# A change to a kernel

A Trainium2 kernel in raw Bass. Each change is traced through the code before it is run; then its result is given, and at the end why.

## The inputs

From the reference program:

~~~python
D_MODEL = 1024
BATCH = 1
SEQ = 256
DEPTH = 1
ATTN_HEADS = 8
HEAD_DIM = 64
ATTN_W = ATTN_HEADS * HEAD_DIM
MOBA_BLOCK = 256
MOBA_TOPK = 3
Q_CHUNK = 64
POOL_GROUPS = 4
POOL_GROUP_W = 128
POOL_W = POOL_GROUPS * POOL_GROUP_W
POOL_WINDOWS = (2, 4, 8, 16)
NUM_BUCKETS = 32
MAX_DISTANCE = 128
D_FF = 2816
CONV_W = 3
EPS = 1e-6
IN_W = 3 * ATTN_W + POOL_W + 2 * D_MODEL
DEPTH_2 = 2
N_MIXERS = 2
A_Q_HEADS = D_MODEL // HEAD_DIM
A_KV_HEADS = A_Q_HEADS // 4
A_GROUP = A_Q_HEADS // A_KV_HEADS
WINDOW = 128
B_HEADS = D_MODEL // HEAD_DIM
BLOCK = 128
REL_BUCKETS = 32
REL_MAX_DIST = 128
FORGET_BIAS_INIT = 2.0
N_A_LAYERS = (DEPTH_2 + 1) // 2
N_B_LAYERS = DEPTH_2 // 2
A_IN = (A_Q_HEADS + 2 * A_KV_HEADS) * HEAD_DIM
B_IN = 3 * B_HEADS * HEAD_DIM + B_HEADS
_drawn_inputs = setup_inputs
def setup_inputs(seed=0):
    out = dict(first_inputs(seed))
    for name, value in second_inputs(seed + 1).items():
        if name != "x":
            out[name + "_2"] = value
    return out
def setup_inputs(seed=0):
    import zlib
    import numpy as np
    out = dict(_drawn_inputs(seed))
    spreads = {}
    factors = {'ada_b': 3.575,
     'norm1_g': 8.0,
     'q_norm_g': 8.0,
     'k_norm_g': 8.0,
     'rel_bias': 8.0,
     'pool_scale': 8.0,
     'w_branch_attn': 6.409,
     'norm2_g': 8.0,
     'conv_b': 8.0,
     'norm_g_2': 7.436,
     'swa_q_g_2': 8.0,
     'swa_k_g_2': 8.0,
     'swa_sink_2': 64.0,
     'fox_b_f_2': 28.769,
     'fox_q_g_2': 8.0,
     'fox_k_g_2': 8.0}
    for name, (base, spread) in spreads.items():
        noise = np.random.default_rng([zlib.crc32(name.encode()), seed]).standard_normal(out[name].shape)
        drawn = base * np.exp(spread * noise) if base else spread * noise
        out[name] = __import__('jax').numpy.asarray(drawn.astype(out[name].dtype))
    for name, factor in factors.items():
        out[name] = (out[name] * factor).astype(out[name].dtype)
    return out
~~~

## The kernel

This version passes the check below. Parts that the changes do not touch are left out, as marked.

~~~python
from contextlib import ExitStack
import numpy as np
import concourse.bass as bass
from concourse import mybir
F32 = mybir.dt.float32
F32R = mybir.dt.float32r
BF16 = mybir.dt.bfloat16
ALU = mybir.AluOpType
ACT = mybir.ActivationFunctionType
P = 128
D = 1024
T = 256
KD = D // P
FF = 2816
HD = 64
UNIT = 2048
CW = 256
NBUF = 3
PRO_PE = [0, 2]
PRO_DVE = [1, 3, 4, 5, 6, 7]
PRO = len(PRO_PE)
FIT = FF // CW
PAIRS = (FIT - 1) // 2
EPS = 1e-6
NEG = -1e30
LOWEST = -3e38
KINDS = ["moba", "conv", "ffn", "swa", "ffn", "ffn", "fox", "ffn"]
NUNITS = {"moba": 24, "conv": 3 * FIT, "ffn": 3 * FIT, "swa": 10, "fox": 16}
N_ADA = [16, 12, 12, 12, 12, 12, 12, 0]
W0 = [sum(NUNITS[k] for k in KINDS[:s]) for s in range(len(KINDS) + 1)]
A0 = [len(PRO_DVE) + sum(N_ADA[:s]) for s in range(len(KINDS) + 1)]
FFN_NO = [sum(k in ("conv", "ffn") for k in KINDS[:s]) for s in range(len(KINDS))]
HEADS = {"moba": 8, "swa": 16, "fox": 16}
HEAD0 = [sum(HEADS.get(k, 0) for k in KINDS[:s]) for s in range(len(KINDS))]
QK_UNITS = {"moba": [0, 1, 2, 3], "swa": [0, 2, 3, 4, 5], "fox": list(range(8))}
QK0 = [sum(len(QK_UNITS.get(k, [])) for k in KINDS[:s]) for s in range(len(KINDS))]
V_UNITS = {"moba": [4, 5], "swa": [1], "fox": [8, 9, 10, 11]}
V0 = [sum(len(V_UNITS.get(k, [])) for k in KINDS[:s]) for s in range(len(KINDS))]
# ... lines 39 to 48 stand in the diff
def taken_by_dve(n):
    return n - taken_by_pe(n)
C_ADAB, C_N1, C_N2, C_NG2 = 0, 64, 72, 80
C_ADAB2, C_CONVB, C_PSCALE, C_GAIN = (128, 256), 200, 244, 248
C_CONVW = (328, 384, 428)
K_IDENT, K_HEADS, K_TRI, K_MASK, K_DUP, K_INV, K_END = 0, 128, 256, 384, 640, 896, 960
WINDOWS = (2, 4, 8, 16)
ROWS_LOADED = 23 * 16
SMALL_LOADED = 9 * 16
def at(base, i=None, per=0):
    return base if i is None else i * per + base
def build(nc, a, consts, buckets, out):
    ctx = ExitStack()
    with ctx:
        def sb(name, shape, dt=F32):
            return ctx.enter_context(nc.sbuf_tensor(name, shape, dt))
        def sem(name):
            return ctx.enter_context(nc.semaphore(name))
        raw = sb("raw", [P, NBUF, UNIT])
        hi = sb("hi", [P, NBUF, UNIT], F32R)
        lo = sb("lo", [P, NBUF, UNIT], F32R)
        ada = sb("ada", [P, 2, KD, CW])
        ada_sum = sb("ada_sum", [P, 2, CW])
        xT = sb("xT", [P, KD, T])
        h_hi = sb("h_hi", [P, KD, T], F32R)
        h_lo = sb("h_lo", [P, KD, T], F32R)
        QT = sb("QT", [P, 8, T])
        KT = sb("KT", [P, 8, T])
        V = sb("V", [P, 2, D])
        o_hi = sb("o_hi", [P, 8, T], F32R)
        o_lo = sb("o_lo", [P, 8, T], F32R)
# ... lines 80 to 93 left out
        c_act = sb("c_act", [P, 16])
# ... lines 95 to 107 left out
        banks = [ctx.enter_context(nc.psum_tensor(f"bank{b}", [P, 512], F32)) for b in range(8)]
        A, G, M, S = banks[0:4], banks[4:6], banks[6], banks[7]
# ... lines 110 to 127 left out
        ada_full = [sem(f"ada_full{n}") for n in range(2)]
# ... lines 129 to 140 left out
        ada_direct = sem("ada_direct")
# ... lines 142 to 176 left out
        def ada_source(s, b):
            if s == 0:
                return ada_1[:, :, 2 * D + CW * b:2 * D + CW * (b + 1)]
            l, stage = divmod(s - 1, 3)
# ... lines 181 to 185 left out
        def unit_source(s, m):
            kind = KINDS[s]
            if kind == "moba":
# ... lines 189 to 191 left out
                if m < 20:
                    w = a["w_branch_attn"][0] if m % 2 == 0 else a["w_branch_pool"][0]
                    half = (m - 16) // 2
                    return all_rows(w)[:, :, 512 * half:512 * (half + 1)], 4
                return all_rows(a["w_out"][0])[:, :, CW * (m - 20):CW * (m - 19)], KD
            if kind == "swa":
# ... lines 198 to 212 left out
        def _(sp):
# ... lines 214 to 220 left out
            def load_ada(s, b, i=None):
                old = A0[s] + b - 2
                if old in DIRECT_UNITS:
                    sp.wait_ge(ada_direct, taken_by_pe(old) + 1)
# ... lines 225 to 227 left out
                slot = (A0[s] + b) % 2
                sp.dma_start(ada[:, slot, :, :], ada_source(s, n)).then_inc(ada_full[slot], 16)
# ... lines 230 to 232 left out
            for r in range(8):
# ... lines 234 to 240 left out
                else:
# ... lines 242 to 244 left out
                    sp.dma_start(ada[:, n % 2, :, :], src).then_inc(ada_full[n % 2], 16)
            for s, kind in enumerate(KINDS):
                if kind in HEADS:
                    after = ADA_AFTER[kind]
                    b = 0
                    for m in range(NUNITS[kind]):
                        load(W0[s] + m, *unit_source(s, m))
                        while b < N_ADA[s] and (m >= 2 * b if b < 2 else after[b - 2] + NBUF <= m):
                            load_ada(s, b)
                            b += 1
                    late = list(range(b, N_ADA[s]))
                else:
# ... lines 257 to 264 left out
                    for b in range(2 if N_ADA[s] else 0):
                        load_ada(s, b)
                    with sp.Fori(0, PAIRS) as i:
                        for e in range(2):
# ... lines 269 to 272 left out
                            if N_ADA[s]:
# ... lines 274 to 282 left out
        def _(pool):
# ... lines 284 to 313 left out
        def _(act):
# ... lines 315 to 320 left out
            def split_through(s, u):
                nonlocal next_hi
                while next_hi <= W0[s] + u and next_hi < W0[-1]:
                    split_hi(next_hi)
                    next_hi += 1
# ... lines 326 to 395 left out
            def exps(s, h):
# ... lines 397 to 401 left out
                if KINDS[s] == "swa":
                    ins = nc.scalar.activation(st[:, 6:8], st[:, 6:8], ACT.Exp)
                ins.then_inc(exp_done, 1)
            def pt_copy(s, h):
# ... lines 406 to 410 left out
                if KINDS[s] != "fox":
# ... lines 412 to 427 left out
            nc.scalar.activation(c_act[:, :], S[:, 0:16], ACT.Silu).then_inc(c_done, 1)
# ... lines 429 to 444 left out
            for s, kind in enumerate(KINDS):
                base = W0[s]
                norm_stats(s)
                split_through(0, 1)
# ... lines 449 to 458 left out
                elif kind == "moba":
                    for u in range(4):
                        split_through(s, u + 2)
# ... lines 462 to 466 left out
                    split_through(s, 6)
# ... lines 468 to 471 left out
                    for t in range(HEADS[kind] + 4):
                        attention_step(s, t)
                        if t == 2:
                            split_through(s, 7)
                            v_copy(s, 1)
                        if t in (4, 6):
                            split_through(s, 8 + (t - 4) // 2)
# ... lines 479 to 481 left out
                    for r in range(8):
                        split_through(s, 10 + r)
                        act.wait_ge(unit_done, base + 9 + r)
                        dst = (TB[:, 8 + 2 * r:10 + 2 * r, :] if r < 4 else
                               (QT if r < 6 else KT)[:, 4 + 2 * (r % 2):6 + 2 * (r % 2), :])
                        nc.scalar.activation(dst.rearrange("p a b -> p (a b)"), G[r % 2][:, :],
                                             ACT.Sigmoid).then_inc(sig_ready, 1)
                        if r == 5:
                            for g in range(4):
                                act.wait_ge(pw_done, g // 2 * 2 + 2)
                                nc.scalar.activation(sq[:, g, :], A[g // 2][:, T * (g % 2):T * (g % 2 + 1)], ACT.Copy,
                                                     scale=cols[:, C_PSCALE + g:C_PSCALE + g + 1]).then_inc(ps_ready, 1)
                    split_through(s, NUNITS[kind] + 1)
                elif kind == "swa":
                    split_through(s, 2)
                    q_square(s, 0)
                    split_through(s, 3)
                    q_std(s, 0)
                    v_copy(s, 0)
                    split_through(s, 4)
                    q_copy(s, 0)
                    q_square(s, 2)
                    for q, u in enumerate(QK_UNITS[kind]):
                        if u >= 3:
                            split_through(s, u + 2)
                            q_std(s, q - 1)
                            if u >= 4:
                                q_copy(s, u - 2)
                            if u == 5:
                                for n in range(2):
                                    act.wait_ge(dup_done, n + 1)
                                    nc.scalar.activation(KT[:, 4 + 2 * n:6 + 2 * n, :].rearrange("p a b -> p (a b)"),
                                                         A[2 * n][:, :], ACT.Copy).then_inc(dup_ready, 1)
                            q_square(s, u)
                    q_copy(s, 4)
                    q_std(s, 4)
# ... lines 518 to 524 stand in the diff
                    for u in range(8):
                        split_through(s, u + 2)
                        if u:
                            q_std(s, u - 1)
                        if u >= 2:
                            q_copy(s, u - 2)
                        if u == 1:
                            act.wait_ge(fz_ready, 2)
                            nc.scalar.activation(fz[:, 2, :], fz[:, 1, :], ACT.Exp).then_inc(f_exp, 1)
                            act.wait_ge(f_exp, 1)
                            nc.scalar.activation(fz[:, 3, :], fz[:, 2, :], ACT.Ln, bias=ones[:, 0:1]).then_inc(f_ln, 1)
                        q_square(s, u)
                    split_through(s, 10)
                    q_std(s, 7)
                    q_copy(s, 6)
                    v_copy(s, 0)
                    q_copy(s, 7)
                    for t in range(HEADS[kind] + 4):
# ... lines 543 to 549 stand in the diff
        def _(dve):
            pool_steps = 0
            def split_lo(w, i=None):
                dve.wait_ge(hi_ready, at(w + 1, i, 6))
                nc.vector.tensor_tensor(lo[:, split_of(w), :], raw[:, raw_of(w), :],
                                        hi[:, split_of(w), :].bitcast(F32), ALU.subtract).then_inc(lo_ready, 1)
            def ada_unit(s, b, i=None):
                ada_sum_of(A0[s] + b, 0 if s == 0 else 8, i)
            def ada_sum_of(n, c, i=None):
                slot, m = n % 2, taken_by_dve(n)
                dve.wait_ge(ada_full[slot], at(16 * (n // 2 + 1), i, 16))
                if m >= 2:
                    dve.wait_ge(ada_used, at(m - 1, i, 2))
                acc = ada_sum[:, m % 2, :]
                nc.vector.tensor_scalar(acc, ada[:, slot, 0, :], c_act[:, c:c + 1], None, ALU.mult).then_inc(ada_step, 1)
                for k in range(1, KD):
                    dve.wait_ge(ada_step, at(7 * m + k, i, 14))
                    nc.vector.scalar_tensor_tensor(acc, in0=ada[:, slot, k, :], scalar=c_act[:, c + k:c + k + 1],
                                                   in1=acc, op0=ALU.mult, op1=ALU.add
                                                   ).then_inc(ada_step if k < KD - 1 else ada_ready, 1)
            next_lo = 0
            def split_through(s, u):
                nonlocal next_lo
                while next_lo <= W0[s] + u:
                    split_lo(next_lo)
                    for b, m in enumerate(ADA_AFTER[KINDS[s]]):
                        if m == next_lo - W0[s] and b not in DIRECT[KINDS[s]]:
                            ada_unit(s, b)
                    next_lo += 1
            def mod_columns(s):
                par = s % 2
                if s == 0:
                    dve.wait_ge(pro_done, PRO)
                    dve.wait_ge(ada_used, len(PRO_DVE))
                    nc.vector.tensor_tensor(modc[:, 0, 0:16], M[:, 0:16], cols[:, 0:16], ALU.add).then_inc(mod_ready, 1)
                    dve.wait_ge(mod_ready, 1)
                    gain = C_N1
                elif s == 1:
                    dve.wait_ge(ada_used, taken_by_dve(A0[1]))
                    dve.wait_ge(ada_direct, taken_by_pe(A0[1]))
                    nc.vector.tensor_tensor(gate0[:, :], M[:, 0:8], cols[:, 16:24], ALU.add)
                    nc.vector.tensor_tensor(modc[:, 1, :], M[:, 8:32], cols[:, 24:48], ALU.add).then_inc(mod_ready, 1)
                    dve.wait_ge(mod_ready, 3)
                    gain = C_N2
                else:
                    l, stage = divmod(s - 2, 3)
                    first = C_ADAB2[l] + 24 * stage
                    dve.wait_ge(ada_used, taken_by_dve(A0[s]))
                    dve.wait_ge(ada_direct, taken_by_pe(A0[s]))
                    nc.vector.tensor_tensor(modc[:, par, :], M[:, 0:24], cols[:, first:first + 24], ALU.add).then_inc(mod_ready, 1)
# ... lines 600 to 625 left out
            def ffn_step(s, j, i=None):
# ... lines 627 to 629 left out
                if KINDS[s] == "conv":
                    def taps(q0):
                        dve.wait_ge(cv_ready, at(4 * j + q0 + 2, i, 8))
                        for back, c0, ready in ((1, C_CONVW[1], tap_done), (2, C_CONVW[0], conv_done)):
                            for q in (q0, q0 + 1):
                                tile = 2 * j + q % 2 + (FF // P) * (q // 2)
                                col = cols[:, c0 + tile:c0 + tile + 1] if i is None else cols[:, bass.ds(i * 4 + c0 + tile, 1)]
# ... lines 637 to 662 left out
                if N_ADA[s]:
# ... lines 664 to 670 left out
            def q_norm(s, u):
# ... lines 672 to 674 left out
                is_q, n = {"moba": (u < 2, u % 2), "swa": (u >= 2, u - 2 if u >= 2 else 0),
                           "fox": (u % 2 == 0, u // 2)}[kind]
                gain = C_GAIN + {"moba": 0, "swa": 2, "fox": 4}[kind] + (0 if is_q else 1)
# ... lines 678 to 680 left out
                if is_q and kind != "fox":
# ... lines 682 to 684 left out
            def max_of(s, h):
# ... lines 686 to 690 left out
                if kind == "fox":
# ... lines 692 to 700 left out
                least = sink[:, h:h + 1] if kind == "swa" else LOWEST
# ... lines 702 to 709 left out
                if kind == "swa":
# ... lines 711 to 714 left out
            def normalise(s, h):
# ... lines 716 to 718 left out
                if KINDS[s] == "swa":
# ... lines 720 to 722 left out
                dve.wait_ge(den_ready, n + 1 + (h + 1 if KINDS[s] == "swa" else 16 if KINDS[s] == "fox" else 0))
# ... lines 724 to 738 left out
            def out_units(s):
                kind = KINDS[s]
                for o in range(4):
                    u = OUT_UNITS[kind] + o
                    split_through(s, u + 1)
# ... lines 744 to 746 left out
                split_through(s, NUNITS[kind] + 1)
# ... lines 748 to 752 left out
            def pool_branch(g):
# ... lines 754 to 757 left out
                while shift < w:
# ... lines 759 to 768 left out
            def merge(half, splits):
                base = W0[0]
                flat = lambda ap: ap.rearrange("p a b -> p (a b)")
                pair = (2 * half, 2 * half + 1)
                ma = lambda n: work[:, 1024 * (n % 2):1024 * (n % 2) + 512]
                mb = lambda n: work[:, 1024 * (n % 2) + 512:1024 * (n % 2 + 1)]
                dve.wait_ge(unit_done, base + 17 + 2 * half)
                if half:
# ... lines 777 to 780 left out
                split_through(0, splits)
                dve.wait_ge(unit_done, base + 18 + 2 * half)
# ... lines 783 to 817 left out
            for n in range(3, len(PRO_DVE)):
                ada_sum_of(n, 0)
            dve.wait_ge(f_hi_done, 1)
            nc.vector.tensor_tensor(f_lo[:, :, :], f_w[:, :, :], f_hi[:, :, :].bitcast(F32), ALU.subtract).then_inc(f_lo_done, 1)
            for s, kind in enumerate(KINDS):
                base = W0[s]
                norm_stats(s)
                if s == 0:
                    mod_columns(0)
                    split_through(0, 1)
                norm_apply(s)
                if kind in ("conv", "ffn"):
                    turns = PAIRS - (s == len(KINDS) - 1)
                    if N_ADA[s]:
                        ada_unit(s, 0)
                    ffn_step(s, 0)
                    with dve.Fori(0, turns) as i:
                        ffn_step(s, 1, i)
                        ffn_step(s, 2, i)
                    for j in range(1 + 2 * turns, FIT):
                        ffn_step(s, j)
                    next_lo = W0[s + 1] + 2
                    for n in range(KD):
                        if n in (0, 2, 4):
                            dve.wait_ge(acc_done, 3 * FFN_NO[s] + n // 2 + 1)
                        if n == 6:
                            dve.wait_ge(unit_done, W0[s + 1])
                        residual(s, n, A[n // 2][:, T * (n % 2):T * (n % 2 + 1)])
                elif kind == "moba":
                    for u in range(4):
                        split_through(s, u + 2)
# ... lines 849 to 859 stand in the diff
                            split_through(s, 8 + (t - 5) // 2)
                    dve.wait_ge(p_ready, 2)
                    for r in range(8):
                        split_through(s, 10 + r)
                        if r < 4:
                            pool_branch(r)
                        if r == 6:
                            pm = sq[:, :, :].rearrange("p a b -> p (a b)")
                            ph = o_hi[:, 4:8, :].rearrange("p a b -> p (a b)")
                            pl = o_lo[:, 4:8, :].rearrange("p a b -> p (a b)")
                            dve.wait_ge(ps_ready, 4)
                            nc.vector.tensor_copy(ph, pm).then_inc(phi_done, 1)
                            dve.wait_ge(phi_done, 1)
                            nc.vector.tensor_tensor(pl, pm, ph.bitcast(F32), ALU.subtract).then_inc(pool_split, 1)
                    split_through(s, 18)
                    dve.wait_ge(sig_ready, 8)
                    merge(0, 19)
                    split_through(s, 20)
                    merge(1, 21)
                    mod_columns(1)
                    out_units(s)
                elif kind == "swa":
                    for q, u in enumerate(QK_UNITS[kind]):
                        split_through(s, u + 2)
                        q_reciprocal(s, u)
                        if q:
                            q_norm(s, QK_UNITS[kind][q - 1])
                    q_norm(s, 5)
# ... lines 888 to 894 stand in the diff
                    for u in range(8):
                        split_through(s, u + 2)
                        if u == 1:
                            dve.wait_ge(fl_done, 1)
                            nc.vector.tensor_tensor(fz[:, 0, :], A[0][:, 0:32], fb[:, :, :].rearrange("p a b -> p (a b)"),
                                                    ALU.add).then_inc(fz_ready, 1)
                            dve.wait_ge(fz_ready, 1)
                            nc.vector.scalar_tensor_tensor(fz[:, 1, :], in0=fz[:, 0, :], scalar=-1.0, in1=fz[:, 0, :],
                                                           op0=ALU.mult, op1=ALU.min).then_inc(fz_ready, 1)
                            dve.wait_ge(f_ln, 1)
                            nc.vector.scalar_tensor_tensor(fz[:, 4, :], in0=fz[:, 0, :], scalar=0.0, in1=fz[:, 3, :],
                                                           op0=ALU.min, op1=ALU.subtract).then_inc(lf_ready, 1)
                        if u == 3:
                            dve.wait_ge(cum_done, 1)
                            nc.vector.tensor_copy(Fq[:, :, :].rearrange("p a b -> p (a b)"), A[0][:, 64:96]).then_inc(fq_ready, 1)
                        if u == 5:
                            dve.wait_ge(ft_done, 1)
                            nc.vector.tensor_scalar(nFT[:, :], A[0][0:16, 128:128 + T], -1.0, None, ALU.mult).then_inc(nft_ready, 1)
                        q_reciprocal(s, u)
                        if u:
                            q_norm(s, u - 1)
                    split_through(s, 10)
                    q_norm(s, 7)
# ... lines 918 to 924 stand in the diff
                    mod_columns(s + 1)
            for b in range(4):
                dve.wait_ge(y_turned, b + 1)
                nc.vector.tensor_copy(V[:, b // 2, 512 * (b % 2):512 * (b % 2 + 1)], (G[0], G[1], M, S)[b][:, :]).then_inc(y_ready, 1)
        @block.tensor
        def _(pe):
            mm = nc.tensor.matmul
            def product(outp, wh, wl, xh, xl, start, stop):
                mm(outp, wh, xh, start=start, stop=False, skip_group_check=True)
                mm(outp, wh, xl, start=False, stop=False, skip_group_check=True)
                return mm(outp, wl, xh, start=False, stop=stop, skip_group_check=True)
            def unit_of(w, tiles):
                s = split_of(w)
                cut = lambda ap: ap[:, s, :].rearrange("p (k n) -> p k n", k=tiles)
                return cut(hi), cut(lo)
            def half(w, bank, n, xh=h_hi, xl=h_lo, last=True):
                if n == 0:
                    pe.wait_ge(lo_ready, w + 1)
                wh, wl = unit_of(w, KD)
                for k in range(KD):
                    ins = product(bank[:, T * n:T * (n + 1)], wh[:, k, P * n:P * (n + 1)], wl[:, k, P * n:P * (n + 1)],
                                  xh[:, k, :], xl[:, k, :], k == 0, k == KD - 1)
                if n == 1:
                    ins.then_inc(unit_done, 1)
            def unit(w, bank, i=None, **kw):
                pe.wait_ge(lo_ready, at(w + 1, i, 6))
                wh, wl = unit_of(w, KD)
                for n in range(2):
                    for k in range(KD):
                        ins = product(bank[:, T * n:T * (n + 1)], wh[:, k, P * n:P * (n + 1)],
                                      wl[:, k, P * n:P * (n + 1)], h_hi[:, k, :], h_lo[:, k, :], k == 0, k == KD - 1)
                ins.then_inc(unit_done, 1)
            def first_unit(s, bank):
                w = W0[s]
                pe.wait_ge(lo_ready, w + 1)
                wh, wl = unit_of(w, KD)
                for k in range(KD):
                    pe.wait_ge(h_ready, KD * s + k + 1)
                    for n in range(2):
                        ins = product(bank[:, T * n:T * (n + 1)], wh[:, k, P * n:P * (n + 1)],
                                      wl[:, k, P * n:P * (n + 1)], h_hi[:, k, :], h_lo[:, k, :],
                                      k == 0 and n == 0, k == KD - 1)
                ins.then_inc(unit_done, 1)
            def v_half(w, bank, n):
                if n == 0:
                    pe.wait_ge(lo_ready, w + 1)
                wh, wl = unit_of(w, KD)
                for k in range(KD):
                    ins = product(bank[:, CW * n:CW * (n + 1)], h_hi[:, k, P * n:P * (n + 1)],
                                  h_lo[:, k, P * n:P * (n + 1)], wh[:, k, :], wl[:, k, :], k == 0, k == KD - 1)
                if n == 1:
                    ins.then_inc(unit_done, 1)
            def ada_reduce(s, b, i=None):
                if b == 0:
# ... lines 979 to 989 stand in the diff
                        ins = mm(M[:, col + c:col + c + 1], w[:, k, P * c:P * (c + 1)], c_act[:, c0 + k:c0 + k + 1],
                                 start=k == 0, stop=k == KD - 1)
                return ins
            def sum_partitions(n, col, i=None):
                m = taken_by_dve(n)
                pe.wait_ge(ada_ready, at(m + 1, i, 2))
                for c in range(2):
                    dst = M[:, col + c:col + c + 1] if i is None else M[:, bass.ds(i * 4 + col + c, 1)]
                    ins = mm(dst, ada_sum[:, m % 2, P * c:P * (c + 1)], ones[:, 0:1], start=True, stop=True)
                ins.then_inc(ada_used, 1)
            def norm(s):
                for k in range(KD):
                    pe.wait_ge(sq_ready, KD * s + k + 1)
                    ins = mm(S[:, 0:T], ones[:, :], sq[:, k % 4, :], start=k == 0, stop=k == KD - 1)
                    if k < KD - 1:
                        ins.then_inc(sq_used, 1)
                ins.then_inc(stats_done, 1)
            def down(w, step, order, i=None):
                pe.wait_ge(lo_ready, at(w + 1, i, 6))
                wh, wl = unit_of(w, 2)
                last = order == "tiles first"
                for n, k in ([(n, k) for n in range(KD) for k in range(2)] if last else
                             [(n, k) for k in range(2) for n in range(KD)]):
                    ins = product(A[n // 2][:, T * (n % 2):T * (n % 2 + 1)], wh[:, k, P * n:P * (n + 1)],
                                  wl[:, k, P * n:P * (n + 1)], hid_hi[:, step % 2, k, :], hid_lo[:, step % 2, k, :],
                                  False, last and k == 1)
                    if last and k == 1 and n in (1, 3, 5):
                        ins.then_inc(acc_done, 1)
                ins.then_inc(unit_done, 1)
            def ffn(s):
                base, f, conv = W0[s], FFN_NO[s], KINDS[s] == "conv"
                for b in range(4):
                    mm(A[b][:, :], zeros[:, 0:P], zeros[:, :], start=True, stop=False, skip_group_check=True)
                first_unit(s, G[0])
                unit(base + 1, G[1])
                if N_ADA[s]:
                    ada_reduce(s, 0)
                with pe.Fori(0, PAIRS) as i:
                    for e in range(2):
# ... lines 1029 to 1038 left out
                        if N_ADA[s]:
                            ada_reduce(s, j, i)
# ... lines 1041 to 1044 left out
            def q_sums(s, u):
# ... lines 1046 to 1049 left out
                for n in range(4):
                    ins = mm(A[1][:, 2 * n:2 * n + 2], sq[:, 2 * (q % 2) + n // 2, P * (n % 2):P * (n % 2 + 1)], head_cols,
                             start=True, stop=True)
                ins.then_inc(qs_done, 1)
            def q_broadcast(s, u):
# ... lines 1055 to 1058 left out
                for n in range(4):
                    for h in range(2):
                        ins = mm(S[HD * h:HD * (h + 1), P * n:P * (n + 1)],
                                 hstd[:, q % 2, 2 * n + h:2 * n + h + 1].to_broadcast([P, HD]), ident, start=True, stop=True)
                ins.then_inc(qb_done, 1)
            def logits(s, h):
# ... lines 1065 to 1069 left out
                k = (KT[row:row + HD, 4 + h // 4, :] if KINDS[s] == "swa" else KT[row:row + HD, h // 2, :])
                mm(L[:, 0:P], q[:, 0:P], k[:, 0:P], start=True, stop=True)
                mm(L[:, P:384], q[:, P:T], k, start=True, stop=True).then_inc(qk_done, 1)
            def turn(s, h):
                n = HEAD0[s] + h
                pe.wait_ge(nm_done, n + 1)
                if n:
                    pe.wait_ge(ptc_done, n)
                for c in range(3):
                    ins = nc.tensor.transpose(A[2][:, P * c:P * (c + 1)], P_of[n % 3][:, P * c:P * (c + 1)], ident)
                ins.then_inc(tr_done, 1)
            def values(s, h):
                n = HEAD0[s] + h
                pair = n // 2
                pe.wait_ge(ptc_done, n + 1)
                if h % 2 == 0 and pair >= 2:
                    pe.wait_ge(olo_done, pair - 1)
                v = h // 4 if KINDS[s] == "swa" else h
                if (KINDS[s] == "swa" and h == 0) or (KINDS[s] != "swa" and h % 4 == 0):
                    pe.wait_ge(v_ready, V0[s] + v // 4 + 1)
                row = HD * (h % 2)
                Z, pt = (A[3], S)[pair % 2], PT_of[n % 2]
                mm(Z[row:row + HD, 0:T], V[:, 0, HD * v:HD * (v + 1)], pt[:, 0:T], start=True, stop=False,
                   skip_group_check=True)
                mm(Z[row:row + HD, P:T], V[:, 1, HD * v:HD * (v + 1)], pt[:, T:384], start=False, stop=True,
                   skip_group_check=True).then_inc(pv_done, 1)
            def attention_step(s, t):
                nh = HEADS[KINDS[s]]
                if t < nh:
                    logits(s, t)
                if 0 <= t - 2 < nh:
# ... lines 1101 to 1109 stand in the diff
                kind = KINDS[s]
                qk = QK_UNITS[kind]
                reduces(s, u)
                if u - 4 in qk:
                    pe.wait_ge(qk_ready, QK0[s] + qk.index(u - 4) + 1)
                if kind == "swa" and u == 5:
                    pe.wait_ge(v_ready, V0[s] + 1)
                do = v_half if u in V_UNITS[kind] else half
                do(W0[s] + u, bank_of(s, u), 0)
                if u - 2 in qk:
                    q_broadcast(s, u - 2)
                if u - 1 in qk:
                    q_sums(s, u - 1)
                do(W0[s] + u, bank_of(s, u), 1)
            def out_units(s, xh, xl):
                kind = KINDS[s]
                for o in range(4):
                    u = OUT_UNITS[kind] + o
                    reduces(s, u)
                    if o >= 2:
                        pe.wait_ge(x_ready, KD * (s + 1) + 2 * (o - 1))
                    half(W0[s] + u, G[o % 2], 0, xh, xl)
                    half(W0[s] + u, G[o % 2], 1, xh, xl)
                reduces(s, NUNITS[kind] + 1)
            def direct(n):
                r = PRO_PE[n]
                pe.wait_ge(raw_full[n], 16)
                times_c(raw[:, n, :].rearrange("p (k n) -> p k n", k=KD), 2 * r, 0).then_inc(pro_done, 1)
            def pro_reduce(n):
                sum_partitions(n, 2 * PRO_DVE[n])
            pe.wait_ge(c_full, 48)
# ... lines 1141 to 1158 left out
            for n in range(2):
                heads = (8, 16)[n]
                mm(G[n][0:heads, 0:384], rel[0:33, 8 * n:8 * n + heads], tables[:, 384 * n:384 * (n + 1)],
                   start=True, stop=True).then_inc(bias_sum, 1)
            norm(0)
            pro_reduce(1)
            direct(1)
            for n in range(2, len(PRO_DVE)):
                pro_reduce(n)
            for s, kind in enumerate(KINDS):
                base = W0[s]
                if s:
                    norm(s)
                if kind in ("conv", "ffn"):
                    ffn(s)
                    if N_ADA[s]:
                        ada_reduce(s, 11)
                elif kind == "moba":
                    first_unit(s, G[0])
                    for u in range(1, 5):
                        q_unit(s, u)
                    q_broadcast(s, 3)
                    for t in range(HEADS[kind] + 3):
                        if t == 0:
                            pe.wait_ge(qk_ready, QK0[s] + 4)
                        attention_step(s, t)
                        if t < 6:
                            u = 5 + t // 2
                            if t % 2 == 0:
                                reduces(s, u)
                            if u == 5:
                                v_half(base + u, G[u % 2], t % 2)
                            else:
                                if t == 2:
                                    pe.wait_ge(v_ready, V0[s] + 1)
# ... lines 1194 to 1201 stand in the diff
                            pe.wait_ge(p_ready, r + 1)
                        else:
                            pe.wait_ge(sig_ready, r - 1)
                        half(base + 8 + r, G[r % 2], 0)
                        half(base + 8 + r, G[r % 2], 1)
                        if r == 5:
                            pe.wait_ge(pool_ready, 4)
                            for g in range(4):
                                mm(A[g // 2][:, T * (g % 2):T * (g % 2 + 1)], pool_w[:, g, :],
                                   std[:, g // 2, T * (g % 2):T * (g % 2 + 1)], start=True, stop=True).then_inc(pw_done, 1)
                    pe.wait_ge(pool_split, 1)
                    for m in range(4):
                        u = 16 + m
                        reduces(s, u)
                        if m >= 2:
                            pe.wait_ge((merge_a, merge_b)[m % 2], 2)
                        pe.wait_ge(lo_ready, base + u + 1)
                        wh, wl = unit_of(base + u, 4)
                        x0 = 4 * (m % 2)
                        for n in range(4):
                            for k in range(4):
                                ins = product(A[2 * (m % 2) + n // 2][:, T * (n % 2):T * (n % 2 + 1)],
                                              wh[:, k, P * n:P * (n + 1)], wl[:, k, P * n:P * (n + 1)],
                                              o_hi[:, x0 + k, :], o_lo[:, x0 + k, :], k == 0, k == 3)
                        ins.then_inc(unit_done, 1)
                    reduces(s, 21)
                    pe.wait_ge(merged, 4)
                    out_units(s, h_hi, h_lo)
                elif kind == "swa":
                    first_unit(s, G[0])
                    for u in range(1, 6):
                        if u == 5:
                            pe.wait_ge(qk_ready, QK0[s] + 2)
                            for g in range(4):
                                dup = kon[:, K_DUP + P * (g % 2):K_DUP + P * (g % 2 + 1)]
                                ins = mm(A[g // 2 * 2][:, T * (g % 2):T * (g % 2 + 1)], dup, KT[:, g // 2, :], start=True, stop=True)
                                if g % 2:
                                    ins.then_inc(dup_done, 1)
                        q_unit(s, u)
                    q_broadcast(s, 4)
                    q_sums(s, 5)
                    q_broadcast(s, 5)
                    pe.wait_ge(dup_ready, 2)
# ... lines 1245 to 1253 stand in the diff
                    first_unit(s, G[0])
                    pe.wait_ge(f_lo_done, 1)
                    for t in range(2):
                        for k in range(KD):
                            ins = product(A[0][:, 16 * t:16 * (t + 1)], h_hi[:, k, P * t:P * (t + 1)],
                                          h_lo[:, k, P * t:P * (t + 1)], f_hi[:, k, :], f_lo[:, k, :], k == 0, k == KD - 1)
                    ins.then_inc(fl_done, 1)
                    for u in range(1, 9):
                        if u == 4:
                            pe.wait_ge(lf_ready, 1)
                            lf = fz[:, 4, :]
                            mm(A[0][:, 64:80], tri, lf[:, 0:16], start=True, stop=True)
                            mm(A[0][:, 80:96], ones[:, :], lf[:, 0:16], start=True, stop=False)
                            mm(A[0][:, 80:96], tri, lf[:, 16:32], start=False, stop=True).then_inc(cum_done, 1)
                        if u == 6:
                            pe.wait_ge(fq_ready, 1)
                            for t in range(2):
                                ins = nc.tensor.transpose(A[0][0:16, P * (t + 1):P * (t + 2)], Fq[:, t, :], ident)
                            ins.then_inc(ft_done, 1)
                        q_unit(s, u)
                    q_broadcast(s, 7)
                    pe.wait_ge(qk_ready, QK0[s] + 8)
                    for t in range(HEADS[kind] + 3):
                        attention_step(s, t)
                        if t in (1, 2, 5, 6, 9, 10):
                            u = 9 + t // 4
                            n = (t - 1) % 4
                            if n == 0:
                                reduces(s, u)
# ... lines 1283 to 1290 stand in the diff
                pe.wait_ge(x_ready, KD * len(KINDS) + 4 * (b % 2) + 4)
                for k in range(4):
                    ins = nc.tensor.transpose((G[0], G[1], M, S)[b][:, P * k:P * (k + 1)],
                                              xT[:, 4 * (b % 2) + k, P * (b // 2):P * (b // 2 + 1)], ident)
                ins.then_inc(y_turned, 1)
def constants():
    k = np.zeros((P, K_END), np.float32)
    i, j = np.arange(P)[:, None], np.arange(P)[None, :]
    k[:, K_IDENT:K_IDENT + P] = i == j
    k[:, K_HEADS:K_HEADS + 2] = i // HD == np.arange(2)[None, :]
    k[:, K_TRI:K_TRI + P] = i <= j
    k[:, K_MASK + P:K_MASK + 2 * P] = np.where(j <= i, 0.0, NEG)
    for h in range(2):
        k[:, K_DUP + P * h:K_DUP + P * (h + 1)] = i == j % HD + HD * h
    for g, w in enumerate(WINDOWS):
        k[:, K_INV + 16 * g:K_INV + 16 * (g + 1)] = 1.0 / np.minimum(np.arange(16) + 1, w)
    return k
def bucket_tables():
    t = np.zeros((33, 2, 384), np.float32)
    for n, window in enumerate((T, P)):
        for x in range(384):
            d = T - 1 - x
            if not 0 <= d < window:
                t[32, n, x] = NEG
            elif d < 16:
                t[d, n, x] = 1.0
            else:
                t[min(16 + int(np.log(d / 16) / np.log(128 / 16) * 16), 31), n, x] = 1.0
    return t.reshape(33, 768)
def kernel(**inputs):
    import concourse.bacc as bacc
    from concourse.bass_utils import run_bass_kernel_spmd
# ... lines 1323 to 1332 left out
~~~

## The check

Each version is built for the chip and then run in the instruction-level simulator with its race detector on. The run must end, and the outputs must be finite and agree with the reference within bounds. A version can fail by a data race, a semaphore race, a deadlock, NaN or inf, wrong values, a read of memory that it has not written, or a refusal by the build. The simulator fills memory that was never written with NaN and refuses most reads of bytes that still belong to an earlier tile. The race detector takes semaphore waits and drains, with what follows from them, as order. Queue order serves between TensorE's matmuls and transposes, except in the row-tile case below; on another engine it does not order a compute instruction's write after an earlier compute instruction's read, whatever the distance. It also counts as data races, when nothing orders them, two engines on one PSUM bank and 32-partition quadrant, reads included; two matmuls from different row tiles of one tiling mode into one bank and quadrant; and two Pool instructions in which different Q7 cores both read or both write the same 16 partitions, the cores being counted from each operand's start partition. A wait on an engine's compute instruction covers its earlier compute instructions. Most reads of SBUF or PSUM bytes last written under another tensor's name are refused, padding included.

## Change 1, to the kernel above

~~~diff
--- before.py
+++ after.py
@@ -39,10 +39,15 @@
 OUT_UNITS = {"moba": 20, "swa": 6, "fox": 12}
 ADA_AFTER = {
     "moba": [1, 2, 3, 4, 5, 6, 7, 8, 9, 10, 11, 12, 13, 14, 15, 20],
-    "swa": [2, 3, 4, 5, 6, 6, 6, 6, 6, 6, 9, 10],
-    "fox": [2, 4, 5, 6, 7, 8, 9, 10, 11, 12, 13, 14],
+    "swa": [2, 3, 4, 5, 6, 6, 6, 6, 8, 9, 9, 10],
+    "fox": [2, 4, 5, 6, 7, 8, 9, 9, 9, 13, 14, 15],
 }
-DIRECT = {"moba": [4, 5, 6, 7, 8, 15], "swa": [4, 5, 6, 7, 8, 9], "fox": [6, 7, 8, 9]}
+DIRECT = {"moba": [6, 7, 8, 15], "swa": [4, 5, 6, 7], "fox": [6, 7, 8]}
+QUARTERS = {
+    "moba": [4, 5, 6, 6, 7, 7, 8, 8, 9, 9, 10, 10],
+    "swa": list(range(1, 17)),
+    "fox": [3, 4, 7, 8, 11, 12, 13, 14, 15, 16, 17, 18],
+}
 DIRECT_UNITS = [A0[s] + b for s, kind in enumerate(KINDS) for b in DIRECT.get(kind, [])]
 def taken_by_pe(n):
     return sum(m < n for m in DIRECT_UNITS)
@@ -518,7 +523,7 @@
                     q_copy(s, 5)
                     for t in range(HEADS[kind] + 4):
                         attention_step(s, t)
-                        if t == 4:
+                        if t == 13:
                             split_through(s, 8)
                     split_through(s, NUNITS[kind] + 1)
                 else:
@@ -543,7 +548,8 @@
                         attention_step(s, t)
                         if t in (3, 7, 11):
                             v = (t - 3) // 4 + 1
-                            split_through(s, 10 + v)
+                            if v < 3:
+                                split_through(s, 10 + v)
                             v_copy(s, v)
                     split_through(s, NUNITS[kind] + 1)
         @block.vector
@@ -849,11 +855,13 @@
                         q_reciprocal(s, u)
                         if u:
                             q_norm(s, u - 1)
-                    split_through(s, 6)
+                    split_through(s, 5)
                     q_norm(s, 3)
                     dve.wait_ge(bias_in, 16)
                     for t in range(HEADS[kind] + 5):
                         attention_step(s, t)
+                        if t == 1:
+                            split_through(s, 6)
                         if t == 3:
                             split_through(s, 7)
                         if t in (5, 7):
@@ -888,7 +896,7 @@
                     dve.wait_ge(bias_in, 32)
                     for t in range(HEADS[kind] + 5):
                         attention_step(s, t)
-                        if t == 5:
+                        if t == 14:
                             split_through(s, 8)
                     out_units(s)
                 else:
@@ -918,7 +926,7 @@
                     dve.wait_ge(bias_in, 48)
                     for t in range(HEADS[kind] + 5):
                         attention_step(s, t)
-                        if t in (4, 8, 12):
+                        if t in (4, 8):
                             split_through(s, 11 + (t - 4) // 4)
                     out_units(s)
                 if s + 1 < len(KINDS) and s > 0:
@@ -979,11 +987,22 @@
                     pe.wait_ge(mod_ready, 2 * s + 2)
                 n = A0[s] + b
                 if n in DIRECT_UNITS:
-                    slot = n % 2
-                    pe.wait_ge(ada_full[slot], 16 * (n // 2 + 1))
-                    times_c(ada[:, slot, :, :], 2 * b, 0 if s == 0 else 8).then_inc(ada_direct, 1)
+                    for quarter in range(4):
+                        direct_quarter(s, b, quarter)
                 else:
                     sum_partitions(n, 2 * b, i)
+            def direct_quarter(s, b, quarter):
+                n = A0[s] + b
+                slot = n % 2
+                if quarter == 0:
+                    pe.wait_ge(ada_full[slot], 16 * (n // 2 + 1))
+                c, half = divmod(quarter, 2)
+                c0 = 0 if s == 0 else 8
+                for k in range(4 * half, 4 * half + 4):
+                    ins = mm(M[:, 2 * b + c:2 * b + c + 1], ada[:, slot, k, P * c:P * (c + 1)], c_act[:, c0 + k:c0 + k + 1],
+                             start=k == 0, stop=k == KD - 1, skip_group_check=True)
+                if quarter == 3:
+                    ins.then_inc(ada_direct, 1)
             def times_c(w, col, c0):
                 for c in range(2):
                     for k in range(KD):
@@ -1101,9 +1120,16 @@
                     turn(s, t - 2)
                 if 0 <= t - 3 < nh:
                     values(s, t - 3)
+                for _ in range(QUARTERS[KINDS[s]].count(t)):
+                    direct_quarter(s, reduced[s], quarters[s] % 4)
+                    quarters[s] += 1
+                    if quarters[s] % 4 == 0:
+                        reduced[s] += 1
             reduced = [0] * len(KINDS)
+            quarters = [0] * len(KINDS)
             def reduces(s, u):
-                while reduced[s] < N_ADA[s] and ADA_AFTER[KINDS[s]][reduced[s]] <= u:
+                while (reduced[s] < N_ADA[s] and ADA_AFTER[KINDS[s]][reduced[s]] <= u
+                       and (reduced[s] not in DIRECT[KINDS[s]] or u > 20)):
                     ada_reduce(s, reduced[s])
                     reduced[s] += 1
             def q_unit(s, u):
@@ -1194,8 +1220,6 @@
                                 if t == 4:
                                     pe.wait_ge(v_ready, V0[s] + 2)
                                 half(base + u, G[u % 2], t % 2)
-                        if t in (6, 8):
-                            reduces(s, 8 + (t - 6) // 2)
                     for r in range(8):
                         reduces(s, 8 + r)
                         if r < 2:
@@ -1245,9 +1269,6 @@
                     pe.wait_ge(qk_ready, QK0[s] + 5)
                     for t in range(HEADS[kind] + 3):
                         attention_step(s, t)
-                        if t in (2, 4, 7, 9, 12, 14):
-                            ada_reduce(s, reduced[s])
-                            reduced[s] += 1
                     pe.wait_ge(olo_done, (HEAD0[s] + HEADS[kind]) // 2)
                     out_units(s, o_hi, o_lo)
                 else:
@@ -1283,8 +1304,6 @@
                                 if u > 9:
                                     pe.wait_ge(v_ready, V0[s] + u - 9)
                             v_half(base + u, G[u % 2], n)
-                        if t == 14:
-                            reduces(s, 12)
                     pe.wait_ge(olo_done, (HEAD0[s] + HEADS[kind]) // 2)
                     out_units(s, o_hi, o_lo)
             for b in range(4):
~~~

### Trace

1. Hunks in order.
   - Tables: `ADA_AFTER`, `DIRECT` and the new `QUARTERS`. These move units between the DVE sum path (`ada_ready`, `ada_used`) and the PE path (`ada_direct`), and move load times of `ada` slots.
   - ACT: swa `split_through(s, 8)` moves from t 4 to 13; fox drops the split of 13 at v = 3.
   - DVE: moba split 6 moves to t 1, swa split 8 to t 14; fox drops split 13 at t 12.
   - PE: `direct_quarter` cuts a direct unit into four runs into bank M. `attention_step` issues them, `reduces` stops at direct units unless `u > 20`, and three in-loop reduce blocks are removed.

2. Is each direct unit reached with the right `reduced[s]`?
   - moba: `q_unit` 1..4 reduces b0..b3. t = 0 gives `reduces(s,5)`, b4; t = 2 gives `reduces(s,6)`, b5; so `reduced` is 6. The quarters at t = 4,5,6,6 do b6, 7,7,8,8 do b7, 9,9,10,10 do b8. The loop has 11 trips (0..10), so all twelve run and `reduced` is 9. b9 to b14 follow at u = 10..15. b15, threshold 20, passes `u > 20` at `reduces(s, 21)`.
   - swa: u = 1..5 does b0..b3. Quarters at 1..16 of 19 trips do b4..b7, leaving 8. Then u = 8 does b8, u = 9 does b9 and b10, and `reduces(s,11)` does b11.
   - fox: u up to 8 does b0..b5. t = 3,4,7,8 do b6, 11..14 b7, 15..18 b8; the last trip is 18. Then b9, b10, b11 at u = 13, 14, 15. The counts close exactly.

3. Does splitting a PSUM group break its sum? Quarter 0 starts column 2b with k 0..3, quarter 1 continues k 4..7; quarters 2 and 3 do column 2b+1. The Trainium skill's PSUM page says a start clears the has_written bits of the whole bank in the written quadrants, so a `sum_partitions` with `start=True` on M between quarters 0 and 1 would lose half the sum. Between moba t = 4 and t = 5 stands `reduces(s,7)`, where `reduced[s]` is 6 and in `DIRECT`, so it does nothing. In fox between t = 3,4 and 7,8 the calls at u = 10 are blocked likewise, and swa has no reduces in its loop. Printed attention matmuls write A[2], A[3], S and `L`; the binding of `L` is left out. Quarter 2's start clears bits of a finished column and leaves its data. The sum holds.

4. Who else touches M while it is open? `mod_columns` reads it only after `ada_used >= taken_by_dve(A0[s])` and `ada_direct >= taken_by_pe(A0[s])`, which include every unit of the stage. The next stage's b0 waits `mod_ready` 2s+2. No engine pair meets on M.

5. Can a load overwrite an `ada` slot under quarters? `load_ada` for n+2 waits `ada_direct >= taken_by_pe(old)+1`; the increment sits on quarter 3's last matmul, and matmuls complete in order. Quarter 0 waits `ada_full[slot]`, and the same fill serves quarters 1..3. Closed by that wait.

6. Does SP stall in a cycle? Rule: load b follows unit `after[b-2]+3`.
   - moba: b8 after unit 10, waiting for b6 (PE t 6); b9 after unit 11, for b7 (t 8); b10 after unit 12, for b8 (t 10). PE in the loop uses units 5..7, ACT and DVE split to 9. Unit 10 is already in, so nothing waits back.
   - swa: at m = 9, b6 waits t 4, b7 t 8, b8 t 12, b9 t 16. Units through 9 are loaded, and the loop needs no more.
   - fox: at m = 12, b8 waits t 8, b9 t 14, b10 t 18. Units 13..15 come only after t 18. PE uses 9..11 in the loop; ACT stops at 12 through `if v < 3`, and DVE stops at 12 through `t in (4, 8)`. Either old split of 13 would have stood in front of later attention steps; both are gone.

7. Do the new DVE sums have their inputs?
   - moba b4 comes after `split_lo(5)`: m = 10, waiting `ada_used >= 9`, reached when PE does b2 at u = 3. b4's load follows unit 6. PE waits for b4 at t = 0 after `logits(0)`; the DVE does it before its loop.
   - b5 comes in DVE t = 1, before PE's t = 2 reduce. ACT has split 6 before its loop, and PE issues `logits(1)` earlier. The inner DVE attention lines are left out, but PE t = 2 lies later than what a step 1 can ask by the printed pipeline.
   - swa b8 is summed at DVE t = 14, after its load, which waits PE t = 12; ACT splits 8 at t 13.

8. swa b9 and b10 both follow `split_lo(9)`. b10 overwrites the sum buffer of b8 and waits for b8's `ada_used`. PE does b8 in `reduces(s,8)`, before the `x_ready` wait of o = 2. Units 6 and 7 before it need only splits the DVE has already made. So PE reaches it.

9. Late loads: old swa gave after[9]+3 = 9, so `late` was empty. Now b10 needs 8+3 = 11 and b11 needs 12, past m = 9, so `late` is [10, 11]; fox b11 needs 16 past 15, so `late` is [11]. The lines that issue them, in the following ffn branch, are left out. If they stand with that stage's first three unit loads, those loads need swa units 7, 8, 9 split, and the DVE splits 9 before it waits for b10; fox likewise splits 15 before b11. An issue after a fourth load would stall, but no printed line shows one.

10. Operands: quarter matmuls are fp32 SBUF operands, 128 stationary columns, one moving column, into M, as in the old `times_c`. Inside `direct_quarter` the local `half` shadows the function only there. `quarters` is bound before the calls run. No new memory is allocated.

11. Weighing: the riskiest new access is the M group left open across quarters, closed by the `reduced[s] not in DIRECT` guard. The remaining doubt is the newly used `late` path. No fault follows from the printed lines, so the forecast is a pass.

Verdict before the run: it passes the check (chance of passing: 77 in 100).

### Result

The version passed the check.

## Why change 1 passed

A near version deadlocked:

~~~text
DeadlockException: Deadlock detected!
simulate(): machine quiescent with 16 timeline(s) still parked — deadlock:
  Core 0: PE waits for ACT, ACT waits for SP, SP waits for PE.
  The program has branches, so an instruction said to be still to come may never run.
  Core 0: PE is stuck at I-10592 (Matmult, kernel.py:1097): ptc_done (Sem181) is 34 and must be >= 35. ACT I-2018 (Activation, kernel.py:418) would add 1, but comes 6 instructions after I-2009, where ACT is stuck; 5 more instructions would add to it.
  Core 0: ACT is stuck at I-2009 
~~~

From that version to this one:

~~~diff
--- before.py
+++ after.py
@@ -549,5 +549,6 @@
                         if t in (3, 7, 11):
                             v = (t - 3) // 4 + 1
-                            split_through(s, 10 + v)
+                            if v < 3:
+                                split_through(s, 10 + v)
                             v_copy(s, v)
                     split_through(s, NUNITS[kind] + 1)
~~~

The weak place is the fox loop on ACT. By the code, `load_ada` makes SP wait on `ada_direct` for a direct unit, and those waits stand in the same queue as the unit loads. After the load of m = 12, the rule `after[b - 2] + NBUF <= m` admits b8, b9 and b10, since 9 + 3 = 12. They wait for b6, b7 and b8. `QUARTERS["fox"]` ends these at PE steps t = 8, 14 and 18. Unit 13 is loaded only afterwards.

In the near version ACT asked for unit 13 at t = 11 (v = 3, `split_through(s, 13)`). PE needs ACT's later `ptc_done` to reach t = 14. HEAD0 for fox is 8 + 16 = 24, so the message's value 34 means ten heads copied, and the 35 asked for is reached at t = 13, where `turn` takes head 11. Unit b7 lacks its last two quarters there (those of t = 13 and 14), so SP is likely stuck on b9's load; the excerpt prints no SP instruction. That gives the message's ring: PE for ACT, ACT for SP, SP for PE. `if v < 3:` stops ACT at unit 12, and the split of 13 moves behind the loop to `split_through(s, NUNITS[kind] + 1)`.

On a chip. No chip run of this version is shown, and a pass in the simulator leaves that open.

The trace in hindsight. The forecast was right. Step 6 decided it: its fox times t 8, 14 and 18 recount correctly, and it names `if v < 3` as what keeps ACT off unit 13 during the loop. Step 9 rested on the left-out lines that issue `late`, and step 7 partly on left-out DVE attention lines; step 3 noted that the binding of `L` is not printed. The pass settles those doubts for the simulator. That the old DVE split of 13 alone would also hang, as step 6 implies, is not run.

To carry over. When loads that wait on a consumer share one queue with other loads, and the consumer's release is moved later, find the step of each release and check that no engine feeding that consumer first asks for a load queued behind the wait.
